# A change to a kernel

A Trainium2 kernel in raw Bass. Each change is traced through the code before it is run; then its result is given, and at the end why.

## The inputs

From the reference program:

~~~python
D_MODEL = 1024
BATCH = 1
SEQ = 128
DEPTH = 2
DEC_BATCH = 1
DEC_SEQ = 256
PAST_LEN = 128
GRID_W = 64
ROPE_BASE = 10000.0
N_HEADS = 8
N_KV_HEADS = 2
GROUPS = N_HEADS // N_KV_HEADS
HEAD_DIM = 64
WINDOW = 128
BLOCK = 128
Q_DIM = N_HEADS * HEAD_DIM
KV_DIM = N_KV_HEADS * HEAD_DIM
POOL_SIZES = (2, 4, 8, 16)
N_POOL_GROUPS = len(POOL_SIZES)
POOL_DIM = D_MODEL // 2
POOL_GROUP_DIM = POOL_DIM // N_POOL_GROUPS
IN_DIM = Q_DIM + 2 * KV_DIM + POOL_DIM
MIX_OUT = Q_DIM + POOL_DIM
CONV_DIM = D_MODEL
CONV_WIDTH = 31
N_KEYS = 128
N_EXPERTS = N_KEYS * N_KEYS
PEER_HEADS = 8
PEER_QDIM = 256
PEER_HALF = PEER_QDIM // 2
PEER_TOPK = 16
PEER_CHUNK = 128
N_ATTN_LAYERS = (DEPTH + 1) // 2
N_CONV_LAYERS = DEPTH // 2
EPS = 1e-6
NEG = -1e30
kernel_name = "hybrid_prefix_diffusion_step"
_drawn_inputs = setup_inputs
def setup_inputs(seed: int = 0) -> dict:
    key = jax.random.key(seed)
    ks = iter(jax.random.split(key, 40))
    nrm = lambda shape, s=1.0: jax.random.normal(next(ks), shape, jnp.float32) * s
    D = D_MODEL
    L, LA, LC = DEPTH, N_ATTN_LAYERS, N_CONV_LAYERS
    return {
        'x_prompt': nrm((BATCH, SEQ, D)),
        'x_sample': nrm((DEC_BATCH, DEC_SEQ, D)),
        'c': nrm((DEC_BATCH, D)),
        'cache_k': nrm((DEC_BATCH, LA, PAST_LEN, N_KV_HEADS, HEAD_DIM)),
        'cache_v': nrm((DEC_BATCH, LA, PAST_LEN, N_KV_HEADS, HEAD_DIM)),
        'c_ctx': nrm((D,)),
        'mod_w': nrm((L, D, 6 * D), 0.5 * D ** -0.5),
        'mod_b': nrm((L, 6 * D), 0.02),
        'norm_mix_g': 1.0 + nrm((L, D), 0.1),
        'norm_ffn_g': 1.0 + nrm((L, D), 0.1),
        'w_in': nrm((LA, D, IN_DIM), D ** -0.5),
        'attn_sink': nrm((LA, N_HEADS)),
        'w_pool': nrm((LA, N_POOL_GROUPS, POOL_GROUP_DIM, POOL_GROUP_DIM), POOL_GROUP_DIM ** -0.5),
        'pool_scale': 1.0 + nrm((LA, POOL_DIM), 0.1),
        'w_out': nrm((LA, MIX_OUT, D), MIX_OUT ** -0.5),
        'conv_w1': nrm((LC, D, 2 * CONV_DIM), D ** -0.5),
        'conv_b1': nrm((LC, 2 * CONV_DIM), 0.02),
        'conv_dw': nrm((LC, CONV_WIDTH, CONV_DIM), CONV_WIDTH ** -0.5),
        'conv_dw_b': nrm((LC, CONV_DIM), 0.02),
        'conv_ln_g': 1.0 + nrm((LC, CONV_DIM), 0.1),
        'conv_ln_b': nrm((LC, CONV_DIM), 0.02),
        'conv_w2': nrm((LC, CONV_DIM, D), CONV_DIM ** -0.5),
        'conv_b2': nrm((LC, D), 0.02),
        'peer_wq': nrm((L, D, PEER_HEADS * PEER_QDIM), D ** -0.5),
        'peer_keys': nrm((L, PEER_HEADS, 2, N_KEYS, PEER_HALF), PEER_HALF ** -0.5),
        'peer_u': nrm((L, N_EXPERTS, D), D ** -0.5),
        'peer_v': nrm((L, N_EXPERTS, D), 1.0),
        'final_norm_g': 1.0 + nrm((D,), 0.1),
    }
def setup_inputs(seed=0):
    import zlib
    import numpy as np
    out = dict(_drawn_inputs(seed))
    spreads = {}
    factors = {'attn_sink': 6.1,
     'conv_b1': 4.651,
     'conv_dw_b': 3.775,
     'conv_ln_b': 4.989,
     'conv_b2': 3.75}
    for name, (base, spread) in spreads.items():
        noise = np.random.default_rng([zlib.crc32(name.encode()), seed]).standard_normal(out[name].shape)
        drawn = base * np.exp(spread * noise) if base else spread * noise
        out[name] = __import__('jax').numpy.asarray(drawn.astype(out[name].dtype))
    for name, factor in factors.items():
        out[name] = (out[name] * factor).astype(out[name].dtype)
    return out
~~~

## The kernel

This version passes the check below. Parts that the changes do not touch are left out, as marked.

~~~python
from contextlib import ExitStack
import concourse.bass as bass
from concourse import mybir
import numpy as np
ALU = mybir.AluOpType
ACT = mybir.ActivationFunctionType
AX = mybir.AxisListType
F32 = mybir.dt.float32
F32R = mybir.dt.float32r
BF16 = mybir.dt.bfloat16
U32 = mybir.dt.uint32
P = 128
D = 1024
KC = D // P
# ... lines 15 to 18 left out
DEPTH = 2
EPS = 1e-6
NEG = -1e30
GRID_W = 64
# ... lines 23 to 31 left out
PAD = max(POOL_SIZES) // 2
POOL_W = PAD + CTX + PAD + LAT + PAD
CONV_WIDTH = 31
CPAD = CONV_WIDTH // 2
CONV_IN = CPAD + CTX + CPAD + LAT + CPAD
CONV_OUT = CONV_IN - 2 * CPAD
CONV_DVE = 6
N_KEYS = 128
PEER_HEADS = 8
HS = 2 * PEER_HEADS
TOPK = 16
LOWEST = -3.0e38
NS = CTX
ND = T - NS
# ... lines 46 to 52 left out
SPAN = 16
PIECE_AT = (1, 4, 7, 10)
PIECES = len(PIECE_AT)
A_PAIRS = 4
TURN = 2 * SPAN
TURNS = N_KEYS // TURN
HOTS = 2
SETS = CHUNK // TOK
SLOTS = PEER_HEADS * TOPK
# ... lines 62 to 70 left out
assert TAIL_STEPS * TAIL_EVERY == TAIL and PER_EIGHT * (TURN // 8) % UVBUFS == 0
WBUFS = 4
WORK = 16600
# ... lines 74 to 85 stand in the diff
_m = _r = 0
for _name, _count in SEGMENTS:
# ... lines 88 to 93 left out
def since(engine, semaphore, count):
    if isinstance(count, int) and count <= 0:
        return
    engine.wait_ge(semaphore, count)
def rounds(engine, count, body, peel=False):
    if peel:
        body(0)
    with engine.Fori(int(peel), count) as i:
        body(i)
def constants():
# ... lines 104 to 107 left out
    cols = (t % GRID_W).astype(np.float32)[None, :] * freqs[:, None]
    ang = np.concatenate([rows, rows, cols, cols, rows, rows, cols, cols], 0).astype(np.float32)
    turn = np.zeros((P, P), np.float32)
# ... lines 111 to 129 left out
def build(nc, io):
    ctx = ExitStack()
    with ctx:
        def sb(name, shape, dt=F32):
            return ctx.enter_context(nc.sbuf_tensor(name, shape, dt))
        def sem(name):
            return ctx.enter_context(nc.semaphore(name))
# ... lines 137 to 146 left out
        cvec = sb("cvec", [P, KC, 2])
        keys = sb("keys", [P, HS, N_KEYS])
        mod = sb("mod", [P, MOD_BLOCKS, 2])
        mod_b = sb("mod_b", [P, MOD_BLOCKS])
# ... lines 151 to 156 left out
        cvecs = sb("cvecs", [P, 4, KC])
        gb2 = sb("gb2", [P, KC, 2])
        turn = sb("turn", [P, P])
        ident = sb("ident", [P, P])
# ... lines 161 to 171 left out
        work = sb("work", [P, WORK])
        ps = ctx.enter_context(nc.psum_tensor("ps", [P, 8, 512], F32))
        PROJ = 0
        ACC = 2
# ... lines 176 to 188 left out
        oh2 = hots[:, 2 * D:3 * D].rearrange("p (b q k) -> p b q k", b=HOTS, k=P)
        oh1 = hots[:, 3 * D:4 * D].rearrange("p (b q k) -> p b q k", b=HOTS, k=P)
        diag = hots[:, 0:CONV_WIDTH * P].rearrange("p (j k) -> p j k", k=P)
# ... lines 192 to 197 stand in the diff
            if at is not None:
                place[0] = at
            n = int(np.prod(shape))
            v = work[:, place[0]:place[0] + n]
            place[0] += n
            assert place[0] <= WORK, place[0]
            names = "abcd"[:len(shape)]
            return v if len(shape) == 1 else v.rearrange(
                f"p ({' '.join(names)}) -> p {' '.join(names)}", **dict(zip(names, shape)))
# ... lines 207 to 213 left out
        qk_at = place[0]
        qk = region(5, T)
        turned = region(5, LAT)
        v_at = place[0]
        v_nat = region(NT, P)
        u_pad = region(NG, POOL_W)
        sums_at = place[0]
# ... lines 221 to 224 left out
        p_t = ((region(512), region(ROW - 512)),
               (ga[:, :, :].rearrange("p a t -> p (a t)")[:, D:D + 512], idle[:, ROW:ROW + ROW - 512]))
        sm = region(3, 5, 3)
# ... lines 228 to 240 stand in the diff
        vals = region(NT, HS, TOPK)
        key_us = region(NT, HS, TOPK)
        key_m = region(NT, HS, TOPK).bitcast(U32)
# ... lines 244 to 258 left out
        mod_late = region(MSLOTS, D, at=4096)
# ... lines 260 to 262 left out
        c_loaded = sem("c_loaded")
        mod_raw = [sem(f"mod_raw{j}") for j in range(MSLOTS)]
        raw_ready = [sem(f"raw_ready{j}") for j in range(RING)]
        consts_ready = sem("consts_ready")
        pads_ready = sem("pads_ready")
# ... lines 268 to 276 stand in the diff
        hi_ready = sem("hi_ready")
        lo_ready = sem("lo_ready")
# ... lines 279 to 307 left out
        s_done = sem("s_done")
        s_taken = sem("s_taken")
        a_stored = [sem(f"a_stored{j}") for j in range(2)]
# ... lines 311 to 325 left out
        rows_used = sem("rows_used")
# ... lines 327 to 338 left out
        conv_taken = sem("conv_taken")
# ... lines 340 to 347 left out
        def one(ap, n):
            return ap[bass.ds(n, 1)].rearrange("a p n -> (a p) n")
# ... lines 350 to 359 left out
        block = ctx.enter_context(nc.Block())
        @block.sync
        def _(sp):
            def conditioning():
                sp.dma_start(c_all, io["c"]).then_inc(c_loaded, 16)
            def mod_load(n):
                if n >= MSLOTS:
                    sp.wait_ge(mod_summed, 2 * (n - MSLOTS + 1))
                sp.dma_start(mod_w[:, n % MSLOTS, :], one(io["mod_w"], n)).then_inc(mod_raw[n % MSLOTS], 16)
            def load(name, n, m_mod):
                sp.dma_start(raw[:, m_mod % RING, :], one(io[name], n)).then_inc(raw_ready[m_mod % RING], 16)
            def stream(name, first, count, body):
                m0, r0 = M0[name] + first, R0[name] + first
                if count == body:
                    for j in range(body):
                        sp.wait_ge(lo_ready, r0 + j - RING + 1)
                        load(name, first + j, m0 + j)
                    return
                with sp.Fori(0, count // body) as i:
# ... lines 379 to 414 stand in the diff
            for m in range(RING):
                stream("out", RING + m, 1, 1)
                mod_load(n + m)
            for layer in range(DEPTH):
                stream(f"wq{layer}", 0, RING, RING)
                if layer == 0:
                    sp.wait_ge(mod_summed, 2 * MOD_EARLY)
                    sp.dma_start(keys[:, :, :], io["keys"][0]).then_inc(keys_loaded, 16)
                stream(f"wq{layer}", RING, HS - RING, 4)
                stream(f"u{layer}", 0, N_KEYS - SPAN, 4)
                for s in range(2):
                    sp.wait_ge(g_stored[s], 16 * (layer + 1) * (NCHUNK // 2))
                    sp.wait_ge(a_stored[s], 16 * (layer * (N_KEYS // 4) + A_PAIRS // 2))
                for n in range(PIECES):
                    stream(f"u{layer}", N_KEYS - SPAN + n * (SPAN // PIECES), SPAN // PIECES, SPAN // PIECES)
                    gates(0, 0, n)
                    sp.dma_start(a_in[:, 2 * n:2 * n + 2, :].rearrange("p a t -> p (a t)"),
                                 one(a_dram, n)).then_inc(a_loaded[n], 16)
                name, v0 = f"v{layer}", M0[f"v{layer}"]
                after = ["w1", None][layer]
# ... lines 435 to 445 stand in the diff
                            return
                        sp.wait_ge(block_done, i * TURN + (v0 + j + 1))
                        if not final or j < TURN - RING:
                            load(name, i * TURN + (j + RING), v0 + j)
                        else:
                            load(after, j - (TURN - RING), v0 + j)
# ... lines 452 to 477 stand in the diff
            sp.wait_ge(out_stored, 16 * KC // 2)
            sp.wait_ge(state_out, 32)
        @block.gpsimd
        def _(pool):
# ... lines 482 to 485 left out
            def low(r, m):
                pool.wait_ge(hi_ready, r + 1)
                nc.gpsimd.tensor_tensor(w_lo[:, m % RING, :], raw[:, m % RING, :],
                                        w_hi[:, m % RING, :].bitcast(F32), ALU.subtract).then_inc(lo_ready, 1)
# ... lines 490 to 510 left out
            def settle(ins):
                steps[0] += 1
                ins.then_inc(window_done, 1)
                pool.wait_ge(window_done, steps[0])
            tt = nc.gpsimd.tensor_tensor
            src, dst = u_pad, sum_a
# ... lines 517 to 552 left out
        def _(act):
            order = [0]
            def settle(ins):
                order[0] += 1
                ins.then_inc(act_order, 1)
                act.wait_ge(act_order, order[0])
            def high(i, step, m, wait_free=True):
                count = i * (16 * step // RING) + 16 * (m // RING + 1)
                act.wait_ge(raw_ready[m % RING], count)
                if wait_free:
                    act.wait_ge(block_done, i * step + (m - RING + 1))
                nc.scalar.activation(w_hi[:, m % RING, :], raw[:, m % RING, :], ACT.Copy).then_inc(hi_ready, 1)
            def ahead(i, step, m):
                if not any(M0[v] <= m + LEAD < M0[v] + N_KEYS for v in ("v0", "v1")):
                    high(i, step, m + LEAD, wait_free=m + LEAD >= RING)
            def projected(i, step, m):
                act.wait_ge(block_done, i * step + (m + 1))
            def conditioning(n):
                act.wait_ge(c_loaded, 16 * n)
                nc.scalar.activation(c_all, c_all, ACT.Silu).then_inc(c_ready, 1)
            act.wait_ge(consts_ready, 1)
# ... lines 574 to 579 stand in the diff
                nc.scalar.activation(unused[:, :], ones[:, 0:1], function)
# ... lines 581 to 586 left out
            def normalise(n):
                root(T)
# ... lines 589 to 597 stand in the diff
                for k in range(KC):
# ... lines 599 to 603 left out
            def high_operand(k):
# ... lines 605 to 611 stand in the diff
                        projected(i, 4, m0 + j)
                        for g, start, n in SEGS:
                            k = i * 4 + j
                            col = bass.ds(i * 4 + ((layer * 6 + part) * KC + j), 1)
# ... lines 616 to 621 left out
            def attention():
# ... lines 623 to 635 left out
                for c in range(10):
# ... lines 637 to 644 left out
                    src = ps[:, PROJ + (R0["in"] + c) % 2, :]
                    if c < 5:
                        last = nc.scalar.activation(qk[:, c, :], src[:, 0:T], ACT.Copy)
                    elif c < 9:
                        for g, start, n in SEGS:
                            at = PAD * (g + 1) + start
# ... lines 651 to 763 left out
            def experts(layer):
# ... lines 765 to 769 left out
                def weight(i, per, q):
                    at = bass.ds(i * per + q, 1)
# ... lines 772 to 780 left out
                def with_table(i):
                    for j in range(2 * SETS):
# ... lines 783 to 790 left out
                        nc.scalar.activation(
                            stage[:, s, :, tok:tok + TOK].rearrange("p k t -> p t k"),
                            ps[:, ACC, :].rearrange("p (t k) -> p t k", k=N_KEYS), ACT.Copy).then_inc(g_taken, 1)
# ... lines 794 to 799 left out
                rounds(act, GBLOCKS // (2 * SETS), with_table, peel=layer == 0)
                for j in range(TAIL):
                    plain(0, UBLOCKS + GBLOCKS + j, 1)
# ... lines 803 to 810 stand in the diff
                            act.wait_ge(w_ready, i * 8 + (layer * N_KEYS + j + 1))
                            n = j // 2
                            act.dma_start(a_in[:, 2 * n:2 * n + 2, :].rearrange("p a t -> p (a t)"),
                                          one(a_dram, i * A_PAIRS + (n + A_PAIRS))).then_inc(a_loaded[n], 16)
# ... lines 815 to 841 left out
        def _(dve):
            order = [0]
            def settle(ins):
                order[0] += 1
                ins.then_inc(dve_order, 1)
                dve.wait_ge(dve_order, order[0])
            tt = nc.vector.tensor_tensor
            ts = nc.vector.tensor_scalar
            stt = nc.vector.scalar_tensor_tensor
            def broad(ap, shape, *axes):
                for a in axes:
                    ap = ap.unsqueeze(a)
                return ap.broadcast_to(shape)
# ... lines 855 to 876 stand in the diff
                    layer, which = NORMS[n]
                    at = (layer * 6 + 3 * which + 1) * KC
                    last = stt(scales[:, n], mod[:, at:at + KC, :], 1.0, broad(gains[:, n, :], [P, KC, 2], 2),
                               ALU.add, ALU.mult)
                last.then_inc(scales_ready, 1)
# ... lines 882 to 895 left out
            def scale_of(bank, width):
                ts(stat[:, 0, 0:width], ps[:, bank, 0:width], 1.0 / D, EPS, ALU.mult, ALU.add).then_inc(var_ready, 1)
                inverse_root(roots[0], width)
                roots[0] += 1
            def normalise(n):
# ... lines 901 to 903 left out
                if n == 2 * DEPTH:
                    for k in range(KC):
# ... lines 906 to 919 stand in the diff
                        cols = slice(start, start + count)
                        last = stt(hf[:, k, cols], x[:, k, cols], scales[:, n, k, g:g + 1], r[:, cols], ALU.mult, ALU.mult)
                    last.then_inc(z_ready, 1)
                def low(k):
                    parts[0] += 1
                    dve.wait_ge(hi_part, parts[0])
                    for g, start, count in SEGS:
                        cols = slice(start, start + count)
# ... lines 928 to 931 left out
            def low_operand(k):
                parts[0] += 1
                dve.wait_ge(hi_part, parts[0])
                tt(h_lo[:, k, :], hf[:, k, :], h_hi[:, k, :].bitcast(F32), ALU.subtract).then_inc(operand_ready, 1)
            def square(k):
                tt(hf[:, k, :], x[:, k, :], x[:, k, :], ALU.mult).then_inc(sq_ready, 1)
            def residual(name, k):
                dve.wait_ge(proj_taken, R0[name] + k + 1)
# ... lines 940 to 947 stand in the diff
                    "p (c t) -> p c t", c=5)
                tt(turned, rot, broad(sin, [P, 5, LAT], 1), ALU.mult)
                settle(tt(qk[:, :, CTX:T], qk[:, :, CTX:T], broad(cos, [P, 5, LAT], 1), ALU.mult))
                tt(qk[:, :, CTX:T], qk[:, :, CTX:T], turned, ALU.add).then_inc(roped, 1)
                def late_mod(n):
                    block, k = LATE_MODS + n // MSLOTS * MSLOTS, n % MSLOTS
# ... lines 954 to 957 left out
                def front(n):
# ... lines 959 to 963 left out
                    bank = ACC + 2 * (n % 2)
# ... lines 965 to 1005 left out
            def convolution():
                def product(k):
                    dve.wait_ge(proj_taken, R0["w1"] + 2 * k + 1)
                    dve.wait_ge(block_done, M0["w1"] + 2 * k + 2)
                    for g, start, n in SEGS:
                        at = CPAD * (g + 1) + start
# ... lines 1012 to 1014 left out
                chunks = range(0, CONV_DVE)
                pending = [(n, k, j) for n, k in enumerate(chunks) for j in range(CONV_WIDTH)]
                def taps(count):
                    for n, k, j in pending[:count]:
                        src, w = a_pad[:, k, j:j + CONV_OUT], dw[:, k, j:j + 1]
# ... lines 1020 to 1032 left out
                        if j == CONV_WIDTH - 1:
                            dve.wait_ge(tap_done, (n + 1) * CONV_WIDTH)
                            tt(conv[:, k, :], tap_sum[0], odd[:, 0, :], ALU.add).then_inc(conv_ready, 1)
                    del pending[:count]
                dve.wait_ge(x_ready, KC)
                for k in range(KC):
                    product(k)
# ... lines 1040 to 1045 stand in the diff
                    tt(conv[:, k, :], conv[:, k, :], stat[:, 0, :], ALU.subtract).then_inc(centred, 1)
                dve.wait_ge(mean_done, 2)
                scale_of(ACC + 1, CONV_OUT)
# ... lines 1049 to 1054 stand in the diff
                dve.wait_ge(iota_ready, 2)
                key_u = key_us.bitcast(U32)
                half = PEER_HEADS // 2
                def candidates(t, part):
# ... lines 1059 to 1066 left out
                    at = [slice(h * TOPK, h * TOPK + 8) for h in range(half)]
# ... lines 1068 to 1180 left out
            def sweep(layer):
                base = layer * N_KEYS
                v0 = M0[f"v{layer}"]
                def turn(i, final, mods):
                    for j in range(TURN):
                        span, pair = j // SPAN, j // 2 % A_PAIRS
                        if j % 2 == 0:
                            dve.wait_ge(a_loaded[pair],
                                        i * (16 * TURN // (2 * A_PAIRS)) + 16 * (base // (2 * A_PAIRS) + j // (2 * A_PAIRS) + 1))
                        if j % SPAN == 0:
                            dve.wait_ge(g_loaded[span], i * (16 * PIECES) + 16 * PIECES * (layer * TURNS + 1))
                        dve.wait_ge(block_done, i * TURN + (v0 + j - WBUFS + 1))
                        tt(wf[:, j % WBUFS, :].rearrange("p (c t) -> p c t", t=CHUNK),
                           a_in[:, j % (2 * A_PAIRS), :].rearrange("p (c t) -> p c t", t=CHUNK),
                           g_in[span][:, :, (j % SPAN) * CHUNK:(j % SPAN + 1) * CHUNK], ALU.mult).then_inc(w_ready, 1)
# ... lines 1196 to 1227 stand in the diff
                                          ps[:, Y_SPARSE + half, :]).then_inc(y_taken[half], 1)
                for k in range(KC):
                    dve.wait_ge(y_turned, layer * KC + k + 1)
                    for g, start, n in SEGS:
                        cols = slice(start, start + n)
# ... lines 1233 to 1247 left out
        def _(pe):
            mm = nc.tensor.matmul
            pe.wait_ge(consts_ready, 1)
            operands = [0]
            def project(i, step, m, r, chunks=(), first=0):
                pe.wait_ge(lo_ready, i * step + (r + 1))
                if r >= 2:
                    pe.wait_ge(proj_taken, i * step + (r - 1))
                out, s = ps[:, PROJ + r % 2, 0:T - first], m % RING
                for n, k in enumerate(chunks or range(KC)):
                    if chunks:
                        operands[0] += 1
                        pe.wait_ge(operand_ready, operands[0])
                    cols = slice(k * P, (k + 1) * P)
                    mm(out, w_hi[:, s, cols], h_hi[:, k, first:], start=n == 0, stop=False)
                    mm(out, w_hi[:, s, cols], h_lo[:, k, first:], start=False, stop=False)
                    last = mm(out, w_lo[:, s, cols], h_hi[:, k, first:], start=False, stop=n == KC - 1)
                last.then_inc(block_done, 1)
            def project_pair(m, r):
# ... lines 1267 to 1269 left out
                for k in range(KC):
                    operands[0] += 1
                    pe.wait_ge(operand_ready, operands[0])
                    cols = slice(k * P, (k + 1) * P)
                    for b in range(2):
                        out, s = ps[:, PROJ + (r + b) % 2, 0:T], (m + b) % RING
                        mm(out, w_hi[:, s, cols], h_hi[:, k, :], start=k == 0, stop=False)
                        mm(out, w_hi[:, s, cols], h_lo[:, k, :], start=False, stop=False)
# ... lines 1278 to 1284 stand in the diff
                    project(0, 4, m + 1, r + 1)
                else:
# ... lines 1287 to 1296 stand in the diff
                last.then_inc(stat_ready, 1)
            def attention():
                def scores_of(n):
# ... lines 1300 to 1303 left out
                    bank = ACC + 2 * (n % 2)
# ... lines 1305 to 1373 left out
                    transposes_of(n)
                values_of(N_HEADS - 1)
# ... lines 1376 to 1382 stand in the diff
                    for j in range(CONV_WIDTH):
                        pe.wait_ge(diag_ready, c * CONV_WIDTH + j + 1)
                        last = mm(ps[:, ACC + 2 + c, 0:CONV_OUT], diag[:, j, :], a_pad[:, k, j:j + CONV_OUT],
                                  start=j == 0, stop=j == CONV_WIDTH - 1)
# ... lines 1387 to 1396 stand in the diff
                for k in range(KC):
# ... lines 1398 to 1403 stand in the diff
                pe.wait_ge(keys_loaded, 16 * (layer + 1))
                def queries(i):
                    def score(j):
# ... lines 1407 to 1413 left out
                        last.then_inc(s_done, 1)
# ... lines 1415 to 1427 left out
            def experts(layer):
# ... lines 1429 to 1480 left out
                for k in range(KC):
                    pe.wait_ge(y_taken[k // 4], NT * (layer + 1))
                    for t in range(NT):
# ... lines 1484 to 1506 stand in the diff
                experts(layer)
            column_sums(2 * DEPTH)
def laid_out(i):
    def chunks(w):
        rows, cols = w.shape
# ... lines 1512 to 1517 left out
    w_in = np.concatenate([q, w_in[:, 512:640], w_in[:, 768:], w_in[:, 640:768]], 1)
    w_out = i["w_out"][0]
# ... lines 1520 to 1525 stand in the diff
        "c": np.tile(np.stack([i["c_ctx"], i["c"][0]])[None], (P, 1, 1)),
        "mod_b": columns(i["mod_b"].reshape(DEPTH, 6, D)).reshape(P, MOD_BLOCKS),
        "gains": columns(gains),
        "sink": np.tile(i["attn_sink"][0][None, :], (P, 1)),
# ... lines 1530 to 1532 left out
        "cvecs": columns(np.stack([i["conv_dw_b"][0], i["conv_ln_g"][0], i["conv_ln_b"][0], i["conv_b2"][0]])),
        "w_pool": i["w_pool"][0].transpose(1, 0, 2),
# ... lines 1535 to 1542 stand in the diff
    for layer in range(DEPTH):
        a[f"wq{layer}"] = chunks(i["peer_wq"][layer])
# ... lines 1545 to 1550 left out
def kernel(**inputs):
# ... lines 1552 to 1555 left out
    io = {n: nc.dram_tensor(f"in_{n}", a.shape, mybir.dt.from_np(a.dtype), kind="ExternalInput").ap()
          for n, a in arrays.items()}
    for n, shape in OUTS.items():
        io[n] = nc.dram_tensor(f"out_{n}", shape, F32, kind="ExternalOutput").ap()
# ... lines 1560 to 1566 left out
~~~

## The check

Each version is built for the chip and then run in the instruction-level simulator with its race detector on. The run must end, and the outputs must be finite and agree with the reference within bounds. A version can fail by a data race, a semaphore race, a deadlock, NaN or inf, wrong values, a read of memory that it has not written, or a refusal by the build. The simulator fills memory that was never written with NaN and refuses most reads of bytes that still belong to an earlier tile.

## Change 1, to the kernel above

~~~diff
--- before.py
+++ after.py
@@ -74,12 +74,17 @@
 RING = 4
 LEAD = 2
 MOD_BLOCKS = DEPTH * 6 * KC
-SUM_BLOCKS = MOD_BLOCKS - KC
+PE_PARTS = (0, 1, 8, 9, 10)
+SUM_PARTS = (2, 3, 4, 5, 6, 7, 11)
+HEAD_CHUNKS = 2 * KC
+PSLOTS = 5
+CHUNKS_NORM, CHUNKS_W1, CHUNKS_MEAN, CHUNKS_W2 = range(0, 5), range(5, 12), range(12, 18), range(18, 24)
+SUM_BLOCKS = len(SUM_PARTS) * KC
 MSLOTS = 4
-MOD_EARLY = 4 * KC
-MOD_FIRST = KC
+MOD_EARLY = 3 * KC
 LATE_MODS = MOD_EARLY - 12
-MOD_ROUNDS = (SUM_BLOCKS - MOD_EARLY) // MSLOTS
+MOD_FROM = (MOD_EARLY, 6 * KC)
+MOD_ROUNDS = (3 * KC // MSLOTS, KC // MSLOTS)
 SEGMENTS = [("in", 10), ("out", 8), ("wq0", HS), ("u0", N_KEYS), ("v0", N_KEYS),
             ("w1", 16), ("w2", 8), ("wq1", HS), ("u1", N_KEYS), ("v1", N_KEYS)]
 M0, R0 = {}, {}
@@ -192,6 +197,7 @@
         mod_w = hots[:, :].rearrange("p (s d) -> p s d", s=MSLOTS)
         c_all = keys[:, :, :].rearrange("p a k -> p (a k)").rearrange("p (g d) -> p g d", g=2)
         a_out = ga[:, :, :].rearrange("p a t -> p (a t)")[:, 0:4 * ND].rearrange("p (a t) -> p a t", a=4)
+        c_ps = ps[:, 6:8, :].rearrange("p a b -> p (a b)")
         unread = ga[:, :, :].rearrange("p a t -> p (a t)")[:, 0:D].bitcast(BF16).rearrange("p (g d) -> p g d", g=2)
         place = [0]
         def region(*shape, at=None):
@@ -228,13 +234,13 @@
         pooled = region(NG, T)
         shift_w = [work[:, start + n * D:start + (n + 1) * D] for start, count in ((qk_at, 3), (sums_at, 5))
                    for n in range(count)]
-        shift_rows = work[0:2, sums_at + 5 * D:sums_at + 6 * D]
-        assert qk_at + 3 * D <= v_at and sums_at + 6 * D <= place[0]
+        assert qk_at + 3 * D <= v_at and sums_at + 5 * D <= place[0]
         a_pad = region(KC, CONV_IN, at=0)
         conv = region(KC, CONV_OUT)
         conv_sq = region(KC, CONV_OUT)
         glu = region(2, T)
         odd = region(2, CONV_OUT)
+        part_w = region(PSLOTS, D)
         tap_sum = (ps[:, 6, 0:CONV_OUT], ps[:, 7, 0:CONV_OUT])
         stage = region(2, N_KEYS, CHUNK, at=0)
         s_all = region(NT, HS, N_KEYS, at=0)
@@ -268,9 +274,9 @@
         iota_ready = sem("iota_ready")
         c_ready = sem("c_ready")
         shift_loaded = [sem(f"shift_loaded{k}") for k in range(KC)]
-        shift_summed = sem("shift_summed")
-        shift_copied = sem("shift_copied")
-        shift_done = sem("shift_done")
+        part_loaded = [sem(f"part_loaded{k}") for k in range(PSLOTS)]
+        part_done = sem("part_done")
+        parts_taken = sem("parts_taken")
         mod_summed = sem("mod_summed")
         mod_ready = sem("mod_ready")
         scales_ready = sem("scales_ready")
@@ -379,36 +385,41 @@
                     for j in range(body):
                         sp.wait_ge(lo_ready, i * body + (r0 + j - RING + 1))
                         load(name, i * body + (first + j), m0 + j)
+            def head_chunk(n):
+                since(sp, part_done, n - KC + 1)
+                sp.dma_start(shift_w[n % KC], one(io["part_w"], n)).then_inc(shift_loaded[n % KC], 16)
+            def part_chunk(n):
+                since(sp, part_done, HEAD_CHUNKS + n - PSLOTS + 1 if n >= PSLOTS else 0)
+                sp.dma_start(part_w[:, n % PSLOTS, :], one(io["part_w"], HEAD_CHUNKS + n)).then_inc(part_loaded[n % PSLOTS], 16)
             def gates(i, span, n):
                 rows = slice(n * NCHUNK // PIECES, (n + 1) * NCHUNK // PIECES)
                 sp.dma_start(g_in[span % 2][:, rows].unsqueeze(1),
                              g_spans[:, bass.ds(i * 2 + span, 1), rows]).then_inc(g_loaded[span % 2], 16)
-            def mod_load_late(k):
-                sp.dma_start(mod_late[:, k, :], one(io["mod_w"], MOD_EARLY + k)).then_inc(mod_raw[k], 16)
+            def mod_load_late(layer, k):
+                sp.dma_start(mod_late[:, k, :], one(io["mod_w"], MOD_FROM[layer] + k)).then_inc(mod_raw[k], 16)
             for dst, src in ((x[:, :, :], io["x"]), (mod_b[:, :], io["mod_b"]), (gains[:, :, :], io["gains"]),
                              (ident[:, :], io["c_ident"]), (cvec[:, :, :], io["c_cols"])):
                 sp.dma_start(dst, src).then_inc(first_loaded, 16)
+            for n in range(KC):
+                if n % 4 == 3:
+                    load("in", n // 4, n // 4)
+                head_chunk(n)
+            for n in range(KC, HEAD_CHUNKS):
+                head_chunk(n)
             conditioning()
-            for k in range(KC):
-                if k % 4 == 3:
-                    load("in", k // 4, k // 4)
-                sp.dma_start(shift_w[k], one(io["shift_w"], k)).then_inc(shift_loaded[k], 16)
-                mod_load(k)
+            for n in range(MSLOTS):
+                mod_load(n)
             load("in", 2, 2)
             load("in", 3, 3)
             for dst, src in small:
                 sp.dma_start(dst, src).then_inc(small_loaded, 16)
-            n = MOD_FIRST
+            n = MSLOTS
             for m in range(RING, 10):
                 for _ in range(2):
                     mod_load(n)
                     n += 1
                 stream("in", m, 1, 1)
-            for m in range(RING):
-                if n < MOD_EARLY - 8:
-                    mod_load(n)
-                    n += 1
-                stream("out", m, 1, 1)
+            stream("out", 0, RING, RING)
             while n < MOD_EARLY - 4:
                 mod_load(n)
                 n += 1
@@ -435,11 +446,10 @@
                 stream(name, 0, RING, RING)
                 for s in range(2):
                     sp.wait_ge(a_stored[s], 16 * (layer + 1) * (N_KEYS // 4))
-                if layer == 0:
-                    sp.wait_ge(s_done, HS)
-                    conditioning()
-                    for k in range(MSLOTS):
-                        mod_load_late(k)
+                sp.wait_ge(s_done, (layer + 1) * HS)
+                conditioning()
+                for k in range(MSLOTS):
+                    mod_load_late(layer, k)
                 def turn(i, final, mods):
                     for j in range(TURN):
                         if final and j >= TURN - RING and not after:
@@ -452,26 +462,39 @@
                         span, at = j // SPAN, j % SPAN
                         if at in PIECE_AT and not (final and span):
                             gates(i, span + 1, PIECE_AT.index(at))
-                        if j // 8 in mods and j % 2:
-                            sp.wait_ge(mod_summed, i * TURN + (2 * MOD_EARLY - 8 + j + 1))
-                            k = j % 8 // 2
+                        if span in mods and j % 4 == 3:
+                            k = at // 4
+                            sp.wait_ge(mod_summed, i * (4 * MSLOTS) + 2 * (MOD_FROM[layer] + (span - 1) * MSLOTS + k + 1))
                             sp.dma_start(mod_late[:, k, :],
-                                         one(io["mod_w"], i * (TURN // 8 * MSLOTS) + (MOD_EARLY + j // 8 * MSLOTS + k))
+                                         one(io["mod_w"], i * (2 * MSLOTS) + (MOD_FROM[layer] + span * MSLOTS + k))
                                          ).then_inc(mod_raw[k], 16)
+                assert MOD_ROUNDS == (2 * (TURNS - 1), 2)
+                turn(0, False, (1,))
+                with sp.Fori(1, TURNS - 1) as i:
+                    turn(i, False, () if layer else (0, 1))
+                turn(TURNS - 1, True, ())
                 if layer == 0:
-                    turn(0, False, range(1, 4))
-                    with sp.Fori(1, TURNS - 1) as i:
-                        turn(i, False, range(4))
-                    turn(TURNS - 1, True, range(MOD_ROUNDS - 4 * (TURNS - 1)))
-                else:
-                    with sp.Fori(0, TURNS - 1) as i:
-                        turn(i, False, ())
-                    turn(TURNS - 1, True, ())
-                if layer == 0:
-                    sp.wait_ge(mod_summed, 2 * SUM_BLOCKS)
+                    sp.wait_ge(mod_summed, 2 * MOD_FROM[1])
                     sp.dma_start(keys[:, :, :], io["keys"][1]).then_inc(keys_loaded, 16)
-                    stream("w1", RING, 16 - RING, 4)
-                    stream("w2", 0, 8, 4)
+                    sp.wait_ge(rows_used, SLOTS)
+                    for n in CHUNKS_NORM:
+                        part_chunk(n)
+                    stream("w1", RING, 2, 2)
+                    for n in range(5, 10):
+                        part_chunk(n)
+                        stream("w1", n + 1, 1, 1)
+                    for n in range(10, 15):
+                        stream("w1", n + 1, 1, 1)
+                        part_chunk(n)
+                    for n in range(15, 17):
+                        part_chunk(n)
+                    stream("w2", 0, RING, RING)
+                    for n in range(17, 22):
+                        part_chunk(n)
+                    stream("w2", RING, 2, 2)
+                    for n in range(22, 24):
+                        part_chunk(n)
+                    stream("w2", RING + 2, 2, 2)
             for k in range(0, KC, 2):
                 sp.wait_ge(out_ready, k + 2)
                 sp.dma_start(io["y"][:, k:k + 2], hf[:, k:k + 2, :]).then_inc(out_stored, 16)
@@ -574,6 +597,9 @@
             act.wait_ge(first_loaded, 5 * 16)
             nc.scalar.activation(ident_r[:, :], ident[:, :], ACT.Copy).then_inc(identr_ready, 1)
             nc.scalar.activation(cvec[:, :, :], cvec[:, :, :], ACT.Silu).then_inc(c_ready, 1)
+            act.wait_ge(c_loaded, 16)
+            nc.scalar.activation(c_ps, c_all[:, 0, :], ACT.Silu).then_inc(c_ready, 1)
+            act.wait_ge(c_ready, 2)
             conditioning(1)
             roots = [0]
             def preload(function):
@@ -589,9 +615,6 @@
                 if n == 0:
                     for m in range(LEAD):
                         high(0, 0, m, wait_free=False)
-                    act.wait_ge(shift_summed, 1)
-                    nc.scalar.activation(shift_rows, ps[0:2, ACC + 2:ACC + 4, :].rearrange("p a b -> p (a b)"),
-                                         ACT.Copy).then_inc(shift_copied, 1)
                 if n == 2 * DEPTH:
                     return
                 layer, which = NORMS[n]
@@ -605,7 +628,10 @@
                 nc.scalar.activation(h_hi[:, k, :], hf[:, k, :], ACT.Copy).then_inc(hi_part, 1)
             def gated(name, layer, part):
                 m0 = M0[name]
-                act.wait_ge(mod_ready, [MOD_EARLY - 2 * KC, SUM_BLOCKS][layer] // MSLOTS)
+                if layer == 0:
+                    act.wait_ge(mod_ready, KC // MSLOTS)
+                else:
+                    act.wait_ge(parts_taken, 1)
                 with act.Fori(0, 2) as i:
                     for j in range(4):
                         ahead(i, 4, m0 + j)
@@ -803,8 +829,7 @@
                     if j % TAIL_EVERY == TAIL_EVERY - 1:
                         weight(0, 0, TABLE_STEPS + j // TAIL_EVERY)
                 v0 = M0[f"v{layer}"]
-                if layer == 0:
-                    conditioning(2)
+                conditioning(2 + layer)
                 def beside(i, last):
                     for j in range(8):
                         if j % 2 and not last:
@@ -855,22 +880,23 @@
             nc.vector.memset(ones[:, :], 1.0).then_inc(consts_ready, 1)
             nc.vector.memset(u_pad, 0.0).then_inc(pads_ready, 1)
             dve.wait_ge(first_loaded, 5 * 16)
-            def mod_group(i, step, block, k, g, ring=mod_w):
+            def mod_group(i, step, block, k, g, ring=mod_w, first=None):
                 if k == 0 and g == 0:
                     since(dve, mod_ready, i * (step // MSLOTS) + block // MSLOTS)
                 if g == 0:
                     dve.wait_ge(mod_raw[k], i * (16 * step // MSLOTS) + 16 * (block // MSLOTS + 1))
                 since(dve, mod_summed, i * (2 * step) + (2 * (block + k) + g - 1))
-                nc.vector.tensor_tensor_reduce(unread[:, g, :], ring[:, k, :], c_all[:, g, :], 1.0, 0.0,
+                nc.vector.tensor_tensor_reduce(unread[:, g, :], ring[:, k, :],
+                                               c_all[:, g, :] if g or first is None else first, 1.0, 0.0,
                                                ALU.mult, ALU.add, accum_out=sums[:, k, g:g + 1]).then_inc(mod_summed, 1)
             def mod_bias(i, step, block):
                 dve.wait_ge(mod_summed, i * (2 * step) + (2 * (block + MSLOTS)))
-                at = bass.ds(i * step + (block + KC), MSLOTS)
+                at = bass.ds(i * step + (block + SUM_PARTS[block // KC] * KC - block // KC * KC), MSLOTS)
                 tt(mod[:, at, :], sums[:, :, :], broad(mod_b[:, at], [P, MSLOTS, 2], 2), ALU.add).then_inc(mod_ready, 1)
             def mod_four(i):
                 for k in range(MSLOTS):
                     for g in range(2):
-                        mod_group(i, MSLOTS, 0, k, g)
+                        mod_group(i, MSLOTS, 0, k, g, first=c_ps)
                 mod_bias(i, MSLOTS, 0)
             def mod_scales(norms):
                 for n in norms:
@@ -906,14 +932,11 @@
                         stt(hf[:, k, :], x[:, k, :], gains[:, n, k:k + 1], r, ALU.mult, ALU.mult).then_inc(out_ready, 1)
                     return
                 if n == 0:
-                    dve.wait_ge(c_ready, 2)
-                    rounds(dve, MOD_FIRST // MSLOTS, mod_four, peel=True)
-                    dve.wait_ge(mod_ready, MOD_FIRST // MSLOTS)
+                    dve.wait_ge(part_done, HEAD_CHUNKS)
+                    settle(tt(mod[:, 0:2 * KC, :], ps[:, ACC + 1, 0:4 * KC].rearrange("p (a b) -> p a b", b=2),
+                              broad(mod_b[:, 0:2 * KC], [P, 2 * KC, 2], 2), ALU.add))
                     mod_scales([0])
-                    dve.wait_ge(shift_done, 1)
-                    settle(tt(mod[:, 0:KC, :], ps[:, ACC + 1, 0:2 * KC].rearrange("p (a b) -> p a b", b=2),
-                              broad(mod_b[:, 0:KC], [P, KC, 2], 2), ALU.add))
-                dve.wait_ge(scales_ready, min(n, 2) + 1)
+                dve.wait_ge(scales_ready, n + 1)
                 layer, which = NORMS[n]
                 def scaled(k):
                     for g, start, count in SEGS:
@@ -940,8 +963,8 @@
                 settle(tt(x[:, k, :], x[:, k, :], hf[:, k, :], ALU.add))
                 square(k)
             def attention():
-                with dve.Fori(MOD_FIRST // MSLOTS, LATE_MODS // MSLOTS) as i:
-                    mod_four(i)
+                dve.wait_ge(c_ready, 3)
+                rounds(dve, LATE_MODS // MSLOTS, mod_four, peel=True)
                 dve.wait_ge(small_loaded, 16 * len(small))
                 dve.wait_ge(turn_done, 1)
                 rot = ps[:, ACC:ACC + 3, :].rearrange("p a b -> p (a b)")[:, 0:5 * LAT].rearrange(
@@ -1040,6 +1063,11 @@
                     if k >= 0:
                         taps(12)
                 taps(len(pending))
+                dve.wait_ge(part_done, HEAD_CHUNKS + KC)
+                at = slice((6 + 2) * KC, (6 + 3) * KC)
+                settle(tt(mod[:, at, :], ps[:, ACC + 1, 0:2 * KC].rearrange("p (a b) -> p a b", b=2),
+                          broad(mod_b[:, at], [P, KC, 2], 2), ALU.add))
+                tt(gb2[:, :, :], mod[:, at, :], broad(cvecs[:, 3, :], [P, KC, 2], 2), ALU.mult).then_inc(parts_taken, 1)
                 dve.wait_ge(mean_done, 1)
                 settle(ts(stat[:, 0, :], ps[:, ACC, 0:CONV_OUT], 1.0 / D, None, ALU.mult))
                 for k in range(KC):
@@ -1049,6 +1077,14 @@
                 def scaled(k):
                     tt(conv[:, k, :], conv[:, k, :], stat[:, 2, :], ALU.mult).then_inc(z_ready, 1)
                 pipelined(scaled, low_operand)
+                dve.wait_ge(part_done, HEAD_CHUNKS + 3 * KC)
+                for at, src in ((6 + 3, ps[:, ACC, CONV_OUT + 1:CONV_OUT + 1 + 2 * KC]), (6 + 4, ps[:, ACC + 2, 0:2 * KC])):
+                    cols = slice(at * KC, (at + 1) * KC)
+                    last = tt(mod[:, cols, :], src.rearrange("p (a b) -> p a b", b=2), broad(mod_b[:, cols], [P, KC, 2], 2),
+                              ALU.add)
+                    last.then_inc(parts_taken, 1)
+                dve.wait_ge(parts_taken, 3)
+                mod_scales([3])
                 for k in range(KC):
                     residual("w2", k)
             def top_keys(layer):
@@ -1196,32 +1232,31 @@
                         if j % 8 in SLOT_AT:
                             step(layer, i, PER_EIGHT * (TURN // 8),
                                  TABLE_STEPS + TAIL_STEPS + j // 8 * PER_EIGHT + SLOT_AT.index(j % 8))
-                        if j // 8 in mods:
-                            if layer == 0 and isinstance(i, int) and i == 0 and j == 8:
-                                dve.wait_ge(c_ready, 3)
+                        if span in mods and j % 2:
+                            if isinstance(i, int) and i == 0 and j == SPAN + 1:
+                                dve.wait_ge(c_ready, 4 + layer)
                                 for s in range(2):
-                                    dve.wait_ge(a_stored[s], 16 * (N_KEYS // 4))
-                            block = MOD_EARLY - MSLOTS + j // 8 * MSLOTS
-                            mod_group(i, TURN // 8 * MSLOTS, block, j % 8 // 2, j % 2, mod_late)
-                            if j % 8 == 7:
-                                mod_bias(i, TURN // 8 * MSLOTS, block)
+                                    dve.wait_ge(a_stored[s], 16 * (layer + 1) * (N_KEYS // 4))
+                            block = MOD_FROM[layer] + (span - 1) * MSLOTS
+                            mod_group(i, 2 * MSLOTS, block, j % SPAN // 4, j % 4 // 2, mod_late)
+                            if j % SPAN == SPAN - 1:
+                                mod_bias(i, 2 * MSLOTS, block)
                         if final and layer == 0 and j == SPAN + 8:
                             dve.wait_ge(w_ready, N_KEYS - SPAN)
                             settle(nc.vector.memset(a_pad, 0.0))
+                turn(0, False, (1,))
                 if layer == 0:
-                    turn(0, False, range(1, 4))
                     with dve.Fori(1, TURNS - 1) as i:
-                        turn(i, False, range(4))
-                    turn(TURNS - 1, True, range(MOD_ROUNDS + 1 - 4 * (TURNS - 1)))
+                        turn(i, False, (0, 1))
+                    turn(TURNS - 1, True, (0,))
                 else:
-                    with dve.Fori(0, TURNS) as i:
+                    turn(1, False, (0,))
+                    with dve.Fori(2, TURNS) as i:
                         turn(i, False, ())
                 add_row(layer, 0, 0, SLOTS - 1)
+                dve.wait_ge(mod_ready, (MOD_FROM[layer] // MSLOTS) + MOD_ROUNDS[layer])
                 if layer == 0:
-                    dve.wait_ge(mod_ready, SUM_BLOCKS // MSLOTS)
-                    at = (6 + 2) * KC
-                    settle(tt(gb2[:, :, :], mod[:, at:at + KC, :], broad(cvecs[:, 3, :], [P, KC, 2], 2), ALU.mult))
-                    mod_scales([2, 3])
+                    mod_scales([2])
                 dve.wait_ge(rows_used, (layer + 1) * SLOTS)
                 for half in range(2):
                     nc.vector.tensor_copy(y_rows[:, 0, half * 512:(half + 1) * 512],
@@ -1278,7 +1313,7 @@
                         last = mm(out, w_lo[:, s, cols], h_hi[:, k, :], start=False, stop=k == KC - 1)
                         if k == KC - 1:
                             last.then_inc(block_done, 1)
-            def blocks(name, chunks=()):
+            def blocks(name, chunks=(), beside=()):
                 m, r = M0[name], R0[name]
                 if chunks:
                     project(0, 4, m, r, chunks)
@@ -1287,10 +1322,18 @@
                     project_pair(m, r)
                 for j in range(2, 4):
                     project(0, 4, m + j, r + j)
+                if beside:
+                    for j in range(4, dict(SEGMENTS)[name]):
+                        project(0, 4, m + j, r + j)
+                        if j - 6 in range(len(beside)):
+                            part_chunks(beside[j - 6:j - 5])
+                    return
                 with pe.Fori(1, dict(SEGMENTS)[name] // 4) as i:
                     for j in range(4):
                         project(i, 4, m + j, r + j)
             def column_sums(n):
+                if n == 3:
+                    pe.wait_ge(parts_taken, 3)
                 for k in range(KC):
                     pe.wait_ge(sq_ready, n * KC + k + 1)
                     last = mm(ps[:, ACC, 0:T], ones[:, :], hf[:, k, :], start=k == 0, stop=k == KC - 1)
@@ -1376,7 +1419,8 @@
                 pe.wait_ge(att_taken, PAIRS - 1)
                 blocks("out", [*range(PAIRS, KC), *range(PAIRS)])
             def convolution():
-                blocks("w1")
+                part_chunks(CHUNKS_NORM)
+                blocks("w1", beside=CHUNKS_W1)
                 for c in range(KC - CONV_DVE):
                     k = CONV_DVE + c
                     pe.wait_ge(proj_taken, R0["w1"] + 2 * k + 2)
@@ -1387,10 +1431,10 @@
                         if j < CONV_WIDTH - 1:
                             last.then_inc(diag_used, 1)
                     last.then_inc(conv_done, 1)
+                pe.wait_ge(conv_taken, KC - CONV_DVE)
+                part_chunks(CHUNKS_MEAN)
                 for n, k in enumerate([*range(CONV_DVE, KC), *range(CONV_DVE)]):
-                    if k >= CONV_DVE:
-                        pe.wait_ge(conv_taken, k - CONV_DVE + 1)
-                    else:
+                    if k < CONV_DVE:
                         pe.wait_ge(conv_ready, k + 1)
                     last = mm(ps[:, ACC, 0:CONV_OUT], ones[:, :], conv[:, k, :], start=n == 0, stop=n == KC - 1)
                 last.then_inc(mean_done, 1)
@@ -1398,6 +1442,7 @@
                     pe.wait_ge(csq_ready, k + 1)
                     last = mm(ps[:, ACC + 1, 0:CONV_OUT], ones[:, :], conv_sq[:, k, :], start=k == 0, stop=k == KC - 1)
                 last.then_inc(mean_done, 1)
+                part_chunks(CHUNKS_W2)
                 blocks("w2")
             def scores(layer):
                 m0, r0 = M0[f"wq{layer}"], R0[f"wq{layer}"]
@@ -1484,23 +1529,25 @@
                         last = nc.tensor.transpose(ps[:, Y_BANK[k], t * P:(t + 1) * P], y_rows[:, t, k * P:(k + 1) * P],
                                                    ident[:, :])
                     last.then_inc(y_turned, 1)
-            def first_shift():
+            def part_sums(w, bank, col, k):
+                for o in range(KC):
+                    last = mm(ps[:, bank, col + 2 * o:col + 2 * o + 2], w[:, o * P:(o + 1) * P], cvec[:, k, :],
+                              start=k == 0 and o == 0, stop=k == KC - 1 and o == KC - 1)
+                last.then_inc(part_done, 1)
+            def first_parts():
                 pe.wait_ge(c_ready, 1)
-                for k in range(KC):
-                    pe.wait_ge(shift_loaded[k], 16)
-                    for half in range(2):
-                        last = mm(ps[0:2, ACC + 2 + half, :], cvec[:, k, :], shift_w[k][:, half * 512:(half + 1) * 512],
-                                  start=k == 0, stop=k == KC - 1)
-                last.then_inc(shift_summed, 1)
-                pe.wait_ge(shift_copied, 1)
-                for k in range(KC):
-                    last = mm(ps[:, ACC + 1, 2 * k:2 * k + 2], shift_rows[:, k * P:(k + 1) * P], ident[0:2, 0:2],
-                              start=True, stop=True)
-                last.then_inc(shift_done, 1)
+                for n in range(HEAD_CHUNKS):
+                    pe.wait_ge(shift_loaded[n % KC], 16 * (n // KC + 1))
+                    part_sums(shift_w[n % KC], ACC + 1, n // KC * 2 * KC, n % KC)
+            def part_chunks(chunks):
+                for n in chunks:
+                    pe.wait_ge(part_loaded[n % PSLOTS], 16 * (n // PSLOTS + 1))
+                    bank, col = ((ACC + 1, 0), (ACC, CONV_OUT + 1), (ACC + 2, 0))[n // KC]
+                    part_sums(part_w[:, n % PSLOTS, :], bank, col, n % KC)
             for layer in range(DEPTH):
                 column_sums(2 * layer)
                 if layer == 0:
-                    first_shift()
+                    first_parts()
                 [attention, convolution][layer]()
                 column_sums(2 * layer + 1)
                 scores(layer)
@@ -1520,6 +1567,8 @@
     w_out = np.concatenate([w_out[:512].reshape(N_HEADS, HEAD_DIM, D)[heads].reshape(512, D), w_out[512:]], 0)
     w1 = i["conv_w1"][0].reshape(D, 2, KC, P)[:, ::-1].transpose(0, 2, 1, 3).reshape(D, 2 * D)
     x = np.concatenate([i["x_prompt"][0], i["x_sample"][0]], 0)
+    mod_rows = i["mod_w"].transpose(0, 2, 1).reshape(DEPTH * 6, KC, P, D)
+    mod_cols = i["mod_w"].reshape(DEPTH, KC, P, 6, D).transpose(0, 3, 1, 2, 4).reshape(DEPTH * 6, KC, P, D)
     gains = np.stack([i["norm_mix_g"][0], i["norm_ffn_g"][0], i["norm_mix_g"][1], i["norm_ffn_g"][1], i["final_norm_g"]])
     a = {
         "x": x.T.reshape(KC, P, T).transpose(1, 0, 2),
@@ -1535,8 +1584,8 @@
         "cache_k": i["cache_k"][0, 0].reshape(PAST, P).T,
         "cache_v": i["cache_v"][0, 0].reshape(PAST, P),
         "keys": i["peer_keys"].reshape(DEPTH, HS, N_KEYS, P).transpose(0, 3, 1, 2),
-        "mod_w": i["mod_w"].transpose(0, 2, 1).reshape(MOD_BLOCKS, P, D)[KC:],
-        "shift_w": i["mod_w"][0, :, :D].reshape(KC, P, D),
+        "mod_w": np.concatenate([mod_rows[n] for n in SUM_PARTS]),
+        "part_w": np.concatenate([mod_cols[n] for n in PE_PARTS]),
         "c_cols": columns(np.stack([i["c_ctx"], i["c"][0]])).transpose(0, 2, 1),
         "in": chunks(w_in), "out": chunks(w_out), "w1": chunks(w1), "w2": chunks(i["conv_w2"][0]),
     }
~~~

### Trace

1. Hunks in order.
   - Constants: `PE_PARTS`, `SUM_PARTS`, `MOD_FROM`, and `MOD_ROUNDS` as a pair.
   - Regions: `c_ps` in PSUM banks 6 and 7, `part_w` (5 slots) in `work`, `shift_rows` gone.
   - Semaphores: `part_loaded`, `part_done`, `parts_taken` replace the shift trio.
   - SP: `head_chunk`, `part_chunk`, a new order of early loads, per-layer late loads, chunks mixed into w1 and w2.
   - ACT: a Silu into `c_ps`, no copy of `shift_rows`, new waits in `gated`, `conditioning(2 + layer)`.
   - DVE: `first=c_ps`, a new column map in `mod_bias`, PSUM sums added to `mod`, sweep mods in both layers.
   - PE: `part_sums`, `first_parts`, `part_chunks`, `beside`.
   - Host: `mod_rows` and `mod_cols`.

2. Head chunks. `since(sp, part_done, n - KC + 1)` at n=8 waits for 1, at n=15 for 8, so each slot is free before its refill. PE waits `16 * (n // KC + 1)`: 16, then 32. Could SP and ACT block each other? ACT's `act.wait_ge(c_loaded, 16)` follows the cvec Silu, and PE needs only `c_ready` 1 plus `column_sums(0)`. The printed `square` runs on DVE; the calls for n=0 are left out. No cycle shows.

3. Accumulation in `part_sums`. Eight column pairs share one bank, and `start=k == 0 and o == 0` clears the bank's bits once. The Trainium skill's PSUM page says a later matmul without the first flag overwrites where the bit is clear and adds where it is set. Pairs 1..7 overwrite at k=0 and add afterwards. The second part starts at column 16; its clear touches bits only, and part 0 is already complete. The numbers are right.

4. `c_ps`. It is a PSUM operand beside `ring`, which is in SBUF, so the DVE instruction has one PSUM input. `c_ps` is made from raw `c_all`, and `act.wait_ge(c_ready, 2)` precedes the in-place Silu. DVE waits `c_ready` 3. Later values are 4 and 5, matched by `4 + layer`. Other uses of banks 6 and 7 during attention are left out.

5. Early loads. n goes 4..15 beside in blocks 4..9. `mod_load(15)` waits `mod_summed` 24, which the three `mod_four` rounds reach. Then come 16..19 and 20..23, keeping the old lag behind `MOD_EARLY`. Keys for layer 0 wait for 48 = 24 blocks of 2. The counts agree.

6. Space. CONV_IN is 429 and CONV_OUT 399. 3432 + 3192 + 3192 + 768 + 798 = 11382 elements, plus 5120 gives 16502 of 16600 fp32, 66,008 of 66,400 bytes. It fits.

7. Chunks beside w1. Chunk 5 waits `part_done` 17, met before w1 starts. At j=6 PE takes chunk 5, at j=10 chunk 9, at j=12 chunk 11; SP loads chunk 10 after w1 11 and waits 22, which is chunk 5 done. Chunk 17 waits for chunk 12, in CHUNKS_MEAN. Chunk 23 waits for chunk 18, from CHUNKS_W2, and w2 5 before it needs `lo_ready` only through w2 1, whose `w_hi` is made ahead by ACT. No cycle.

8. Banks of the later parts. Part 8 in bank 3 is read by DVE before `centred`, which precedes the square sums written there. Part 9 sits at columns 400..415 of bank 2; the mean's start clears bits only after the last part-9 chunk, 15, which lies in CHUNKS_MEAN. Part 10 goes to bank 4 after `conv_taken` 2. `column_sums(3)` waits `parts_taken` 3 before bank 2 is overwritten.

9. The column map in `mod_bias`: `block + SUM_PARTS[block // KC] * KC - block // KC * KC`, computed from the static block, with `i * step` added afterwards. Does that hold where a trip's base lies in another part?
   - Rounds i=0..2, block 0: 16, 20, 24, covering part 2 and half of part 3. Right.
   - Static blocks 12, 16, 20: 28, 32, 36. Right.
   - Layer 0 sweep, turn 0, span 1: block 24 gives 40, part 5.
   - Turn 1, span 0: base 20 gives 36 + 8 = 44. Span 1: 40 + 8 = 48. Turn 3: 36 + 24 = 60. Parts 5, 6, 7 are contiguous, so 40..63 are all written.

10. Layer 1, `MOD_FROM[1]` = 48. Turn 0, span 1: block 48, index 6, `SUM_PARTS[6]` = 11, 48 + 88 - 48 = 88, so columns 88..91. Right. Then `turn(1, False, (0,))`: block = 48 + (0 - 1)*4 = 44, index 44 // 8 = 5, `SUM_PARTS[5]` = 7, so 44 + 56 - 40 = 60, plus i*step = 8, giving 68. It writes columns 68..71, in part 8. The data loaded were blocks 52..55, the second half of part 11, which belongs in 92..95. The jump from part 7 to part 11 breaks the static offset.

11. Does any other line write `mod[:, 92:96]`? The PSUM adds cover 0..15, 64..71, 72..79, 80..87. Sums cover 16..63, 88..91 and, by the slip, 68..71. No printed line clears `mod`, an SBUF tensor of its own. Formerly the bias reached every column. Part 11 is layer 1's last modulation part, the FFN gate that follows the shift and scale in 9 and 10. The sweep's closing loop over k, partly left out, is where that gate belongs; it would read 92..95 for k = 4..7.

12. Does something stop the run before that? Semaphores for this group: `mod_raw` is 32 + 16*(11 + 1) = 224, the 14th load; `mod_ready` is awaited at 2 + 11 = 13; the final wait is 12 + 2 = 14, all reached. SP's load index is 48 + 4 + k = 52..55, within 56. The stray write to 68..71 comes after w2's users of part 8, so it hurts nothing.

13. Ranking: steps 2 to 8 give no earlier stop. On every schedule four gate columns stay at the simulator's NaN fill, and the gate multiply would carry NaN into x for chunks 4..7, then through the final column sums into all of y. It is an unwritten read in cause, but it should show as NaN, since no slot of an earlier tile is involved.

Verdict before the run: it produces NaN or inf (chance of passing: 4 in 100).

### Result

The version read memory that it had not written, or went out of bounds.

~~~text
RuntimeError: Attempt to read data for sbuf tensor mod (id: 18) accessed memory that's uninitialized
~~~

## Trying a fix

Steps 10 and 11 found this. The uninitialized bytes of `mod` are most likely columns 92..95, since `turn(1, False, (0,))` writes 68..71 instead. The repair must pick the part from the true block, 8 + 44 = 52, which `mod_bias` can compute when `i` is an integer.

~~~diff
--- before.py
+++ after.py
@@ -892,5 +892,6 @@
             def mod_bias(i, step, block):
                 dve.wait_ge(mod_summed, i * (2 * step) + (2 * (block + MSLOTS)))
-                at = bass.ds(i * step + (block + SUM_PARTS[block // KC] * KC - block // KC * KC), MSLOTS)
+                part = (block + (i * step if isinstance(i, int) else 0)) // KC
+                at = bass.ds(i * step + (block + SUM_PARTS[part] * KC - part * KC), MSLOTS)
                 tt(mod[:, at, :], sums[:, :, :], broad(mod_b[:, at], [P, MSLOTS, 2], 2), ALU.add).then_inc(mod_ready, 1)
             def mod_four(i):
~~~

For `i` = 1 and block 44, `part` becomes 6 and the offset 44 + 88 - 48 + 8 = 92, so columns 92..95 are written. The integer turns 0 and 3 of layer 0 keep 40 and 60. Looped turns keep the old form and stay inside contiguous parts. No wait, count or space changes. The risk is a second fault after the stopped read, such as a race in the layer 1 late loads, whose surroundings are partly left out. Chance of passing: 85 in 100.

The patched version passed the check.

Among the printed calls the patch moves one group's write, from columns 68..71 to 92..95, so the pass bears out that the refused read touched some of 92..95. The line that reads them is left out, and the patched version was not run on a chip. The patch cures the fault and gives nothing up.

"The repair must pick the part from the true block" is too strong: an offset fixed per layer, 16 or 40, serves every group too. A `Fori` trip still uses its static block, safe while the parts from the static block's to the trip's are contiguous.

## Why change 1 failed

The rule comes from the new host order in `SUM_PARTS`: a block's column is its own number plus its part's offset, and an offset looked up at the static block is right for a trip only if the trip's real block has the same offset. In layer 1's turn 1 the static block 44 has offset 16 and the real block 52 has offset 40, so the group went to 68 instead of 92. Before the change, the map was `block + KC` for every block, without a jump, so adding `i * step` after it was exact.

On a chip (not run) the same columns would still not receive their gate values, so a kernel using them would compute with stale bytes: harm, not only a checker's objection.

The trace in hindsight. The trace found the right fault, but the predicted form was wrong: the verdict was NaN or inf, and the run was refused at an uninitialized read of `mod`.

Step 10 decided it, and its arithmetic holds when recounted.

Step 13 is false: "it should show as NaN, since no slot of an earlier tile is involved". The checker reports reads of unwritten bytes without any earlier tile, so its "would carry NaN into x" was never reached.

Step 11 rested on left-out lines for the reader of 92..95. The failing run confirms an unwritten read of `mod` but does not name the columns; the pass after a patch that moves just that group's write supports 92..95. Step 2 left the n = 0 `square` calls unseen.

To carry over. When an index map with jumps is computed from a static block and a trip count is added afterwards, evaluate it for every traced base and trip, above all where the base lies in an earlier part than the trip's real block, and list which columns each write reaches.
